# A change to a kernel

A Trainium2 kernel in raw Bass. Each change is traced through the code before it is run; then its result is given, and at the end why.

## The inputs

From the reference program:

~~~python
D_MODEL = 1024
BATCH = 1
SEQ = 256
DEPTH = 2
N_MIXERS = 2
N_REC_LAYERS = (DEPTH + 1) // 2
N_ATT_LAYERS = DEPTH // 2
EPS = 1e-6
D_RNN = D_MODEL
RG_BLOCKS = 4
RG_BW = D_RNN // RG_BLOCKS
CONV_W = 4
RG_C = 8.0
H_ATT = 16
D_QK = 64
D_V = 64
D_LAT = 128
H_IDX = 8
D_IDX = 64
TOPK_MAX = 256
Q_BLOCK = 128
ATT_SCALE = D_QK ** -0.5
IDX_W_SCALE = (H_IDX ** -0.5) * (D_IDX ** -0.5)
ATT_IN_SPLITS = [H_ATT * D_QK,
                 H_ATT * D_QK + D_LAT,
                 H_ATT * D_QK + D_LAT + H_IDX * D_IDX,
                 H_ATT * D_QK + D_LAT + H_IDX * D_IDX + D_IDX]
ATT_IN_DIM = ATT_IN_SPLITS[-1] + H_IDX
NUM_BUCKETS = 32
MAX_DISTANCE = 128
MAX_EXACT = NUM_BUCKETS // 2
D_FF = 4 * D_MODEL
DEPTH_2 = 1
GRID_W = 64
CTX_LEN = 256
D_BRANCH = D_MODEL // 2
NA_HEAD_DIM = 64
NA_HEADS = D_BRANCH // NA_HEAD_DIM
WIN_ROWS = 8
WIN_COLS = 16
Q_COLS = 16
BAND_COLS = min(Q_COLS + WIN_COLS, GRID_W)
SHORT_CONV_W = 3
CONF_CONV_W = 31
N_BRANCH = 3
NEG_INF = -1e30
def setup_inputs(seed=0):
    out = dict(first_inputs(seed))
    for name, value in second_inputs(seed + 1).items():
        if name != "x":
            out[name + "_2"] = value
    return out
def setup_inputs(seed=0):
    import zlib
    import numpy as np
    out = dict(_drawn_inputs(seed))
    spreads = {}
    factors = {'rec_b_a': 8.0,
     'rec_b_x': 8.0,
     'att_kv_norm_g': 7.488,
     'ctx_2': 2.742,
     'q_norm_g_2': 8.0,
     'k_norm_g_2': 8.0,
     'rpb_2': 52.912,
     'conv_conf_b_2': 8.0,
     'ln_conf_g_2': 5.851,
     'ln_conf_b_2': 25.811}
    for name, (base, spread) in spreads.items():
        noise = np.random.default_rng([zlib.crc32(name.encode()), seed]).standard_normal(out[name].shape)
        drawn = base * np.exp(spread * noise) if base else spread * noise
        out[name] = __import__('jax').numpy.asarray(drawn.astype(out[name].dtype))
    for name, factor in factors.items():
        out[name] = (out[name] * factor).astype(out[name].dtype)
    return out
~~~

## The kernel

This version passes the check below. Parts that the changes do not touch are left out, as marked.

~~~python
from contextlib import ExitStack
import numpy as np
import concourse.bass as bass
from concourse import mybir
ADA_AT = [[], [], [0, 1, 2, 3], [4, 5, 6, 7], [8, 9, 10, 11]]
def plan():
    p = []
    p += [("B", "w_ada_2", 0, 256 * j) for j in ADA_AT[0]]
    p += [("B", "rec_w_in", 0, 1024 + 256 * j) for j in range(4)]
    p += [("R", "rec", 0, half) for half in range(2)]
    p += [("B", "rec_w_in", 0, 256 * j) for j in range(4)]
    p += [("D", "rec_w_out", 0, j) for j in range(4)]
    p += [("B", "w_ada_2", 0, 256 * j) for j in ADA_AT[2]]
    for layer in range(2):
# ... lines 15 to 19 left out
        if layer == 0:
            p += [("B", "w_ada_2", 0, 256 * j) for j in ADA_AT[3]]
            p += [("C", "att_w_in", 0, j) for j in (0, 1)]
# ... lines 23 to 26 left out
    p += [("Q", "w_in_2", 4 * i, 512 * c) for c in (1, 2, 0) for i in (0, 1)]
# ... lines 28 to 32 left out
    for br, name in ((1, "w_out_b_2"), (0, "w_out_a_2"), (2, "w_out_c_2")):
        if br == 2:
            p += [("B", "w_in_2", 0, 5120 + 256 * i) for i in (0, 1)]
        for n in (0, 1):
            p.append(("Q", name, 0, 512 * n))
            p += [("B", "w_in_2", 0, 5632 + 1024 * br + 512 * n + 256 * i) for i in (0, 1)]
    p += [("D", "w_o_2", 0, j) for j in range(4)]
    return p
WIDTH = {"B": 2048, "D": 2048, "Q": 2048, "C": 1056, "R": 2048}
COLS = {}
def columns():
# ... lines 44 to 50 stand in the diff
    ):
        out[name] = at
        at += n
    out["end"] = at
# ... lines 55 to 59 left out
            out += flat(a)
        elif a is not None:
            out.append(a)
    return out
# ... lines 64 to 69 stand in the diff
        self.eng, self.fn, self.after, self.cost, self.dma = eng, fn, flat(after), cost, dma
        self.ways = {eng: (fn, cost)}
        self.first, self.second = eng, None
        if other is not None:
            self.second = other[0]
            self.ways[other[0]] = other[1:]
        self.name, self.prio, self.table = name, prio, table
        self.signals = False
        self.value = 0
class Ring:
    def __init__(self, items):
        self.items, self.n, self.free = list(items), 0, {}
    def take(self):
        i = self.items[self.n % len(self.items)]
        self.n += 1
        return i, self.free.get(i, [])
    def give(self, i, *handles):
        self.free[i] = flat(handles)
# ... lines 88 to 92 left out
class Queues:
# ... lines 94 to 96 left out
    def add(self, eng, fn, after=(), cost=100, dma=None, name="", prio=0, table=None,
            other=None):
        op = Op(eng, fn, after, cost, dma, name, prio + self.bias, table, other)
        self.ops.append(op)
        return op
    def order(self, rounds=8):
        ops = self.ops
        for i, o in enumerate(ops):
# ... lines 105 to 109 left out
        for _ in range(rounds):
# ... lines 111 to 123 left out
    def tails(self, chain):
        state, order = {}, []
        for root in self.ops:
            if root in state:
                continue
            stack = [(root, 0)]
# ... lines 130 to 145 left out
    def pass_(self, chain):
# ... lines 147 to 151 left out
        free = {e: 0.0 for e in queues}
# ... lines 153 to 158 left out
        for _ in range(len(ops)):
# ... lines 160 to 180 left out
            if e == "sp":
                free[e] = t + 60
                bus = max(t, bus) + cost
                o.end = bus + 2000
            else:
                free[e] = o.end = t + cost
# ... lines 187 to 193 left out
    def number(self, queues, sems):
# ... lines 195 to 199 left out
        for e, q in queues.items():
            for o in q:
                if o.dma is not None:
                    o.sem = o.dma
                    count[o.dma] = count.get(o.dma, 0) + 16
                    o.value = count[o.dma]
# ... lines 206 to 210 left out
    def write(self, e, engine, queue, sems):
        seen = {}
        for o in queue:
# ... lines 214 to 220 left out
                    engine.wait_ge(sems[s], v)
                    seen[s] = v
            last = o.fn(engine)
            if o.dma is not None:
                last.then_inc(sems[o.dma], 16)
            elif o.signals:
                last.then_inc(sems[e], 1)
def build(nc: bass.Bass, w, x, ctx, cp, gb, dbias, nbias, uk, uv, out, stop=None, dbg=0):
    F32, F32R = mybir.dt.float32, mybir.dt.float32r
    ALU, AF, AX = mybir.AluOpType, mybir.ActivationFunctionType, mybir.AxisListType
    C = columns()
    PLAN = plan()
    Q = Queues()
    NRAW, NW = 3, 4
    base = [(nc.sbuf_base + 63) // 64 * 64]
# ... lines 236 to 243 left out
    RAW = sb("RAW", [128, NRAW, 2048])
    WH = sb("WH", [128, NW, 2048], F32R)
# ... lines 246 to 250 left out
    XBh = sb("XBh", [128, 8, 256], F32R)
    XBl = sb("XBl", [128, 8, 256], F32R)
    CP = sb("CP", [128, C["end"]])
# ... lines 254 to 272 left out
    (SC, AR, ADA, CS, AB), arena = area(arena, [
        ("SC", [128, 8, 128], F32R), ("AR", [128, 256], F32), ("ADA", [128, 24, 2], F32),
        ("CS", [128, 2, 16], F32), ("AB", [128, 2, 8], F32)])
# ... lines 276 to 280 left out
    def cc(name, i=0, n=1):
        return CP[:, C[name] + i:C[name] + i + n]
    def dve(fn, after, n, kind="tt", **k):
        per = {"tt": 1.04, "cp": 0.52, "ts": 0.52, "stt": 1.04}[kind]
        fixed = {"tt": 70, "cp": 70, "ts": 130, "stt": 130}[kind]
        return Q.add("dve", fn, after, fixed + per * n, **k)
    def act(fn, after, n, ptr=False, **k):
        return Q.add("act", fn, after, 60 + 0.85 * n + (93 if ptr else 0), **k)
    def pool(fn, after, n, **k):
        return Q.add("pool", fn, after, 150 + 2.1 * n, **k)
    def pe(fn, after, cost, **k):
        return Q.add("pe", fn, after, cost, **k)
    def dma(dst, src, after, sem, nbytes, **k):
        return Q.add("sp", lambda e: e.dma_start(dst, src), after, nbytes / 360.0, dma=sem, **k)
    dma_sems = []
    def dsem(name):
        dma_sems.append(name)
        return name
    stack = ExitStack()
    PS = [stack.enter_context(nc.psum_tensor(f"ps{i}", [128, 512], F32)) for i in range(8)]
    free = {i: [] for i in range(8)}
    nh = dve(lambda e: e.memset(NH[:, :], -0.5), [], 8)
    ld_x = [dma(X[:, t, :], x[t * 128:(t + 1) * 128, :], [], dsem(f"x{t}"), 1 << 19, prio=1e8 - t * 2e7) for t in range(2)]
    ld_id = dma(CP[:, 0:128], cp[:, 0:128], [], dsem("id"), 1 << 16, prio=0.9e8)
    ld_rest = dma(CP[:, 128:C["end"]], cp[:, 128:C["end"]], [], dsem("cp"), 512 * (C["end"] - 128))
    ld_cp = [ld_id, ld_rest]
    gring = Ring([0, 1])
    gsems = [dsem("g0"), dsem("g1")]
    def load_g(i):
        s, fr = gring.take()
        return s, dma(GB[:, s, :], gb[i], fr, gsems[s], 1 << 19, prio=0 if i else 0.5e8)
    rsems = [dsem(f"raw{i}") for i in range(NRAW)]
# ... lines 313 to 315 left out
    def chunk(kind, name=None, parts=True):
# ... lines 317 to 324 left out
        ld = dma(RAW[:, r, 0:width], src, wring["read"].get(i - NRAW, []), rsems[r], 512 * width, name=f"ld{i}")
# ... lines 326 to 335 left out
        for a in range(2):
            h = width // 2
            sl = slice(a * h, (a + 1) * h)
            hi = act(lambda e, sl=sl: e.copy(WH[:, s, sl], RAW[:, r, sl]), [ld, rel], h, name=f"hi{i}",
# ... lines 340 to 356 left out
        last = None
# ... lines 358 to 376 left out
        last = after
# ... lines 378 to 416 left out
    def copyhl(dst, srcap, src_f, after, n, war=(), psum=False):
        dh, dl = dst
        hi = act(lambda e: e.copy(dh, srcap), [after, war], n,
# ... lines 420 to 425 left out
    def square_sum(src, n, scale, after, out=None):
# ... lines 427 to 444 left out
    def norm_to(xt, g, g_ld, xready, war, kdeps):
        xh, xl = xt
        used = []
        for t in range(2):
            acc, sq = [], []
            for n in range(2):
                a, o = square_sum(X[:, t, n * 512:(n + 1) * 512], 512, 1.0 / 32, [xready[t][n]])
# ... lines 452 to 455 left out
            for n in range(2):
                sl = slice(n * 512, (n + 1) * 512)
                o = dve(lambda e, sl=sl, t=t, r=r: e.scalar_tensor_tensor(
                    out=XN[:, t, sl], in0=X[:, t, sl], scalar=r, in1=GB[:, g, sl], op0=ALU.mult, op1=ALU.mult),
                    [p, g_ld, xready[t][n], xnfree[t]], 512, "stt")
# ... lines 461 to 471 left out
    def residual(last):
        out = [[None, None], [None, None]]
        for t in range(2):
            for n in range(2):
                b = 2 * t + n
                o = dve(lambda e, t=t, n=n, b=b: e.tensor_tensor(
                    X[:, t, n * 512:(n + 1) * 512], PS[b][:, :], X[:, t, n * 512:(n + 1) * 512], ALU.add),
                    [last[b]], 512)
                free[b] = [o]
                out[t][n] = o
        return out
    XA, XB = (XAh, XAl), (XBh, XBl)
    def kd():
        return {k: [] for k in range(8)}
    def finish(handles):
        so = dsem("out")
        for t in range(2):
            dma(out[t * 128:(t + 1) * 128, :], X[:, t, :], handles, so, 1 << 19, name="out")
    bring = {"r": Ring([0, 1, 2, 3, 4, 5, 6, 7])}
    def put(b, *handles):
        free[b] = flat(handles)
        if b > 5:
            tring.give(b, handles)
    def take():
# ... lines 496 to 501 stand in the diff
    a1 = act(lambda e: e.activation(TH, CV, AF.Tanh, scale=0.5), [ld_cp], 16, table="exp")
    a2 = dve(lambda e: e.scalar_tensor_tensor(out=SV, in0=TH, scalar=1.0, in1=CV, op0=ALU.add, op1=ALU.mult), [a1], 16)
    a2 = dve(lambda e: e.tensor_scalar(SV, SV, 0.5, None, ALU.mult), [a2], 16)
# ... lines 505 to 517 stand in the diff
        o = None
        for half in range(2):
            def fn(e, half=half):
                for k in range(4 * half, 4 * half + 4):
                    h, l = passes(c, k * 256, 256)
                    e.matmul(PS[b][:, 0:256], SC[:, k, :], h, start=k == 0, stop=False)
                    last = e.matmul(PS[b][:, 0:256], SC[:, k, :], l, start=False, stop=k == 7)
# ... lines 525 to 542 stand in the diff
    (XR, XC, RT, IT, STn, AT), _ = area(arena, [
        ("XR", [128, 8, 260], F32), ("XC", [128, 8, 256], F32),
        ("RT", [128, 4, 512], F32), ("IT", [128, 4, 512], F32), ("STn", [128, 4, 512], F32),
        ("AT", [128, 4, 512], F32)])
    LM = stat(16 * 5)
# ... lines 548 to 553 left out
    o1 = small(lambda e: e.tensor_scalar(NL, cc("lam", 0, 8), -1.0, None, ALU.mult), ld_cp)
    o2 = small(lambda e: e.tensor_tensor(AL, NL, cc("lam", 0, 8), ALU.max), o1)
    o3 = act(lambda e: e.activation(EX, AL, AF.Exp, scale=-1.0), [o2], 8, table="exp")
    o4 = small(lambda e: e.tensor_scalar(DN, EX, 2.0, None, ALU.add), o3)
# ... lines 558 to 560 left out
    o8 = small(lambda e: e.tensor_scalar(PO, Z2, 1.0 / 17, 1.0 / 15, ALU.mult, ALU.add), o7)
    for d in (13, 11, 9, 7, 5, 3, 1):
        o8 = small(lambda e: e.tensor_tensor(PO, PO, Z2, ALU.mult), o8)
        o8 = small(lambda e, d=d: e.tensor_scalar(PO, PO, 1.0 / d, None, ALU.add), o8)
# ... lines 565 to 567 left out
    o11 = small(lambda e: e.tensor_tensor(SP, SP, PO, ALU.add), o9, o10)
# ... lines 569 to 575 left out
    def xr_chunk(j):
        c = chunk("B", "rec_w_in")
        b, fr = take()
        last = bchunk(c, XA, b, kda, fr)
        release(c, last)
        use_a.append(last)
        ev = act(lambda e: e.copy(XR[:, 2 * j:2 * j + 2, 3:259], PS[b][:, :].rearrange("p (c s) -> p c s", c=2)),
                 [last], 512, name="xr")
        put(b, ev)
        for ch in (2 * j, 2 * j + 1):
            o = act(lambda e, ch=ch: e.activation(XC[:, ch, :], XR[:, ch, 0:256], AF.Identity, scale=cc("cw", ch), bias=cc("cb", ch)),
                    [ev, zero, ld_cp], 256, True)
            for k in range(1, 4):
                o = dve(lambda e, ch=ch, k=k: e.scalar_tensor_tensor(
                    out=XC[:, ch, :], in0=XR[:, ch, k:k + 256], scalar=cc("cw", 8 * k + ch), in1=XC[:, ch, :],
# ... lines 591 to 597 left out
    for half in range(2):
        c = chunk("R", parts=False)
        rel = []
        for bi in range(2):
            blk = 2 * half + bi
            ri_use[blk] = []
            for which in range(2):
# ... lines 605 to 617 left out
                sig[blk, which] = [act(lambda e, b=b, m=m, dst=dst, bn=bn, blk=blk: e.activation(
                    dst[:, blk, m * 256:(m + 1) * 256], PS[b][:, m * 256:(m + 1) * 256], AF.Sigmoid,
                    bias=cc(bn, 2 * blk + m)), [last, c8_ready, ld_cp], 256, True, table="sig", name="sig") for m in range(2)]
                put(b, sig[blk, which])
# ... lines 622 to 635 left out
    for blk in range(4):
        q = act(lambda e, blk=blk: e.activation(RT[:, blk, :], AT[:, blk, :], AF.Square), [ex[blk], sig[blk, 2]], 512)
        v = dve(lambda e, blk=blk: e.scalar_tensor_tensor(
            out=STn[:, blk, :], in0=RT[:, blk, :], scalar=1.0, in1=STn[:, blk, :], op0=ALU.add, op1=ALU.mult), [q], 512, "stt")
# ... lines 640 to 642 left out
        scans[blk] = [dve(lambda e, blk=blk, m=m: e.tensor_tensor_scan(
            XR[:, 2 * blk + m, 0:256], AT[:, blk, m * 256:(m + 1) * 256], IT[:, blk, m * 256:(m + 1) * 256], 0.0,
            ALU.mult, ALU.add), [u, ex[blk]], 256) for m in range(2)]
    rec_end = []
    for j in range(4):
        c = chunk("B", "rec_w_in")
        b, fr = take()
        last = bchunk(c, XA, b, kda, fr)
# ... lines 651 to 655 left out
        put(b, o)
        y = dve(lambda e, sl=sl: e.tensor_tensor(XC[:, sl, :], XR[:, sl, 0:256], XC[:, sl, :], ALU.mult), [scans[j], o], 512)
        hl = copyhl((XBh[:, sl, :], XBl[:, sl, :]), XC[:, sl, :], XC[:, sl, :], [y], 512)
        kdy[2 * j] = kdy[2 * j + 1] = hl
        rec_end.append(hl)
    bring["r"] = Ring([0, 1, 2, 3, 4, 5])
    g1 = load_g(1)
    last = {}
    dchunks([chunk("D", "rec_w_out"), chunk("D", "rec_w_out")], [0, 2], XB, kdy, True, False, last, False)
    dchunks([chunk("D", "rec_w_out"), chunk("D", "rec_w_out")], [4, 6], XB, kdy, False, True, last, True)
    use_b = [last[b] for b in range(4)]
    xready = residual(last)
    if stop == "rec":
        finish(xready)
        return run(nc, Q, stack, dma_sems)
    def mlp(layer, xready, g, xt_war, arena_war, during=None):
        kda = kd()
        norm_to(XA, g[0], g[1], xready, xt_war, kda)
        (HTh, HTl, RL, SQ), end = area(arena, [
            (f"HTh{layer}", [128, 3, 512], F32R), (f"HTl{layer}", [128, 3, 512], F32R),
            (f"RL{layer}", [128, 2, 512], F32), (f"SQ{layer}", [128, 2, 512], F32)])
        ring = Ring([0, 1, 2])
        ring.free = {i: arena_war for i in range(3)}
        tr = Ring([0, 1])
        tr.free = {i: arena_war for i in range(2)}
        ub = Ring([4, 5])
        use = []
        last = {}
        held = []
        def up(j):
            c = chunk("B", "mlp_w_up")
            b, _ = ub.take()
            o = bchunk(c, XA, b, kda, free[b])
# ... lines 689 to 693 left out
            free[b] = [r]
# ... lines 695 to 700 left out
        def down(js, hs, first, lastone):
            cs = [chunk("D", "mlp_w_down") for _ in js]
# ... lines 703 to 706 left out
            else:
                use2 = {c.i: [] for c in cs}
                for t in range(2):
                    for n in range(2):
                        b = 2 * t + n
                        for q, c in enumerate(cs):
# ... lines 713 to 723 left out
                during(j, end, arena_war)
        down([14, 15], held[14:16], False, True)
        return last, use
    for j in ADA_AT[2]:
        ada(j)
    last, use_a2 = mlp(0, xready, g1, use_a, [rec_end], None)
    xready = residual(last)
    if stop == "mlp0":
        finish(xready)
        return run(nc, Q, stack, dma_sems)
    mlp_end = [last[b] for b in range(4)]
    for j in ADA_AT[3]:
        ada(j)
    g2 = load_g(2)
    kda = kd()
    norm_to(XA, g2[0], g2[1], xready, use_a2, kda)
    (QT, QI, KI, CT, CN, UK, UV, KC, SCO, RLh, MS, BI, BM, LG, PT, QL, OL), _ = area(arena, [
# ... lines 741 to 746 left out
    ld_uk = dma(UK[:, :], uk, ar, dsem("uk"), 1 << 19)
    ld_uv = dma(UV[:, :], uv, ar, dsem("uv"), 1 << 19)
    cs = [chunk("C"), chunk("C")]
    rel = []
    kc = []
    for t in range(2):
        b, fr = take()
        items = [(cs[k // 4], (k % 4) // 2, (k % 4) * 264, k) for k in range(8)]
        o = aform(items, XA, t, b, 264, kda, [fr], True, True)
        rel.append(o)
        ev = act(lambda e, b=b, t=t: e.copy(KC[:, t, :], PS[b][:, 0:264]), [o, ar], 264)
        put(b, ev)
# ... lines 759 to 763 left out
    for t in range(2):
        acc, sq = square_sum(KC[:, t, 128:256], 128, 1.0, [kc[t]])
        r, p = rstd([acc], 1.0 / 128, [sq])
        o = dve(lambda e, t=t, r=r: e.scalar_tensor_tensor(
            out=CN[:, t, :], in0=KC[:, t, 128:256], scalar=r, in1=cc("gkv", 0, 128), op0=ALU.mult, op1=ALU.mult),
# ... lines 769 to 771 left out
        def two(e, b=b, t=t):
            e.transpose(PS[b][:, 0:128], KC[:, t, 0:128], cc("id", 0, 128))
            return e.transpose(PS[b][:, 128:256], CN[:, t, :], cc("id", 0, 128))
        tr = pe(two, [kc[t], o, fr], 220, name="tr")
        e1 = act(lambda e, b=b, t=t: e.copy(KI[:, t * 128:(t + 1) * 128], PS[b][:, 0:128]), [tr, ar], 128)
        e2 = act(lambda e, b=b, t=t: e.copy(CT[:, t * 128:(t + 1) * 128], PS[b][:, 128:256]), [tr, ar], 128)
# ... lines 778 to 780 left out
        wi.append((wt, dve(lambda e, wt=wt, t=t: e.tensor_scalar(wt, KC[:, t, 256:264], (8 ** -0.5) * (64 ** -0.5), None, ALU.mult),
                           [kc[t]], 8)))
# ... lines 783 to 822 left out
        o = dve(lambda e, a1=a1: e.tensor_tensor(SCO[:, a1 - 128:a1], SCO[:, a1 - 128:a1], cc("cmask", 0, 128), ALU.add),
                [sprev[t], ld_cp], 128)
# ... lines 825 to 832 left out
    bisems = [dsem(f"bi{i}") for i in range(4)]
# ... lines 834 to 839 left out
    def head(h):
        m, hp = h // 2, 64 * (h % 2)
        i, fr = biring.take()
        ld = dma(BI[:, i, :], dbias[h], [fr, ar], bisems[i], 1 << 17)
# ... lines 844 to 876 left out
        put(b2, adds)
        bmring.give(j, adds)
        rr = dve(lambda e: e.reciprocal(rc, sums), exs, 2)
        for t, (a0, a1) in enumerate(spans):
            norm.append(dve(lambda e, a0=a0, a1=a1, t=t: e.tensor_scalar(
                LG[:, g, a0:a1], LG[:, g, a0:a1], rc[:, t:t + 1], None, ALU.mult), [rr], a1 - a0, "ts"))
        tb, fr = tring.take()
        def trp(e):
            for n in range(3):
                last = e.transpose(PS[tb][:, n * 128:(n + 1) * 128], LG[:, g, n * 128:(n + 1) * 128], cc("id", 0, 128))
# ... lines 887 to 890 left out
        ev = act(lambda e: e.copy(PT[:, pt, :], PS[tb][:, 0:384]), [tr, fr, ar], 384)
# ... lines 892 to 896 left out
        o = pe(pv, [ev, cn, free[b3]], 650)
        ptring.give(pt, o)
        ol, fr = olring.take()
        oe = act(lambda e: e.copy(OL[:, ol, :], PS[b3][:, 0:256]), [o, fr, ar], 256)
        put(b3, oe)
        if h % 4 == 0:
            bo = otring.take()[0]
            ot["b"], ot["free"], ot["os"] = bo, free[bo], []
        bo = ot["b"]
        col = 256 * ((h % 4) // 2)
        o = pe(lambda e: e.matmul(PS[bo][hp:hp + 64, col:col + 256], UV[:, h * 64:(h + 1) * 64], OL[:, ol, :], start=True, stop=True),
               [oe, ld_uv, ot["free"]], 432)
        olring.give(ol, o)
        ot["os"].append(o)
        if h % 4 == 3:
            k = h // 4 * 2
            src = PS[bo][:, :].rearrange("p (k q) -> p k q", k=2)
            hl = copyhl((XBh[:, k:k + 2, :], XBl[:, k:k + 2, :]), src, src, ot["os"], 512, war_xb, True)
            put(bo, hl)
# ... lines 916 to 918 left out
        heads.append(head(h))
    att_end = heads[-4:]
    g3 = load_g(3)
    last = {}
    dchunks([chunk("D", "att_w_o"), chunk("D", "att_w_o")], [0, 2], XB, kdo, True, False, last, False)
    dchunks([chunk("D", "att_w_o"), chunk("D", "att_w_o")], [4, 6], XB, kdo, False, True, last, True)
    use_b = [last[b] for b in range(4)]
    xready = residual(last)
    if stop == "dsa":
        finish(xready)
        return run(nc, Q, stack, dma_sems)
    for j in ADA_AT[4]:
        ada(j)
    ab = [dve(lambda e, wch=wch: e.scalar_tensor_tensor(
        out=AB[:, wch, :], in0=ADA[:, 8:16, wch], scalar=1.0, in1=cc("g2", 0, 8), op0=ALU.add, op1=ALU.mult),
        [ada_done[j] for j in range(8)], 8) for wch in range(2)]
    shift_ready = [ada_done[j] for j in range(4)]
    kdc = kd()
    def modulated(xt, t, n, tr, b, wch, war, tile, tile_free, kdeps):
        xh, xl = xt
        es = []
        for q4 in range(4):
            k = 4 * n + q4
            es.append(act(lambda e, q4=q4, k=k: e.activation(
                tile[:, q4 * 128:(q4 + 1) * 128], PS[b][:, q4 * 128:(q4 + 1) * 128], AF.Identity,
                bias=ADA[:, k, wch:wch + 1], scale=AB[:, wch, k:k + 1]), [tr, ab, shift_ready, tile_free], 128, True))
# ... lines 945 to 947 left out
        hi = dve(lambda e: e.tensor_copy(dh, src), [es, war], 512, "cp")
        lo = dve(lambda e: e.tensor_tensor(dl, src, dh.bitcast(F32), ALU.subtract), [hi, war], 512)
        for k in range(4 * n, 4 * n + 4):
            kdeps[k].append([hi, lo])
        return [hi, lo]
    tile_ring = Ring([0, 1])
    ctx_end = []
    def during(j, end, war):
# ... lines 956 to 958 left out
        Q.bias = CB
        (CX, TB), _ = area(end, [("CX%d" % t, [128, 1024], F32), ("TB%d" % t, [128, 2, 512], F32)])
        ld = dma(CX[:, :], ctx[t * 128:(t + 1) * 128, :], [war, ctx_end], dsem(f"ctx{t}"), 1 << 19)
# ... lines 962 to 967 left out
        for n in range(2):
# ... lines 969 to 972 left out
            o = modulated(XB, t, n, tr, b, 1, use_b, TB[:, i, :], [fr, war], kdc)
            tile_ring.give(i, o)
            ctx_end.append([o, tr])
        Q.bias = 0
    last, use_a3 = mlp(1, xready, g3, use_d, [att_end], during)
    g4 = load_g(4)
    xready = residual(last)
    if stop == "mlp1":
        finish([xready, ctx_end])
        return run(nc, Q, stack, dma_sems)
    mlp_end = [[last[b] for b in range(4)], ctx_end]
    (YAh, YAl, AZ, TT, NB), at = area(arena, [
        ("YAh", [128, 4, 256], F32R), ("YAl", [128, 4, 256], F32R), ("AZ", [128, 4, 256], F32),
        ("TT", [128, 3, 512], F32), ("NB", [128, 2, 512], F32)])
    (QQ, KT, VV, LG2, P2), _ = area(at, [
        ("QQ", [128, 4, 256], F32), ("KT", [128, 4, 512], F32), ("VV", [128, 4, 512], F32),
        ("LG2", [128, 2, 512], F32), ("P2", [128, 4, 256], F32)])
    (GT, MAC, MTh, MTl), _ = area(at, [
# ... lines 991 to 993 left out
    ttring.free = {i: flat(ar) for i in range(3)}
    kda = kd()
    x1 = [None, None]
    for t in range(2):
        acc, sq = [], []
        for n in range(2):
            a, o = square_sum(X[:, t, n * 512:(n + 1) * 512], 512, 1.0 / 32, [xready[t][n]])
# ... lines 1001 to 1004 left out
        for n in range(2):
            sl = slice(n * 512, (n + 1) * 512)
            o = dve(lambda e, sl=sl, t=t, r=r: e.scalar_tensor_tensor(
                out=X[:, t, sl], in0=X[:, t, sl], scalar=r, in1=GB[:, g4[0], sl], op0=ALU.mult, op1=ALU.mult),
                [p, g4[1], xready[t]], 512, "stt")
# ... lines 1010 to 1013 left out
        x1[t] = used
        r, p = rstd(acc, None, sq)
        trs = []
        for n in range(2):
            sl = slice(n * 512, (n + 1) * 512)
            v = dve(lambda e, sl=sl, t=t, r=r: e.tensor_scalar(XN[:, t, sl], X[:, t, sl], r, None, ALU.mult),
                    [p, used, xnfree[t]], 512, "ts")
            b, tr = transposes(XN[:, t, sl], [v])
            trs.append(tr)
            i, fr = ttring.take()
            o = modulated(XA, t, n, tr, b, 0, use_a3, TT[:, i, :], fr, kda)
            ttring.give(i, o)
        xnfree[t] = trs
    x1 = [x1, xnfree[0], xnfree[1]]
    if stop == "hc":
        so = dsem("out")
        dma(out[0:128, :].rearrange("p (c s) -> p c s", c=4), XBh[:, 0:4, :].bitcast(F32), [kdc[k] for k in range(8)], so, 1 << 18)
        dma(out[128:256, :].rearrange("p (c s) -> p c s", c=4), XBh[:, 4:8, :].bitcast(F32), [kdc[k] for k in range(8)], so, 1 << 18)
        return run(nc, Q, stack, dma_sems)
    if stop == "hA":
        so = dsem("out")
        dma(out[0:128, 0:48], ADA[:, :, :].rearrange("p a b -> p (a b)"), [kdc[k] for k in range(8)]+[kda[0]], so, 1 << 18)
        dma(out[0:128, 48:64], AB[:, :, :].rearrange("p a b -> p (a b)"), [kdc[k] for k in range(8)], so, 1 << 18)
        return run(nc, Q, stack, dma_sems)
    if stop == "x1":
        finish([x1, kda[0], kda[7]])
        return run(nc, Q, stack, dma_sems)
    bring["r"] = Ring([0, 1, 2, 3])
    qg = stat()
    qg_ready = dve(lambda e: e.tensor_scalar(qg, cc("qg"), 0.125, None, ALU.mult), [ld_cp], 1)
    kt_done, vv_done, qq_done = [], {}, []
    def tokens(cs, xt, kdeps, t):
        b, fr = take()
        items = [(cs[k // 4], (k % 4) // 2, (k % 4) * 512, k) for k in range(8)]
        return b, aform(items, xt, t, b, 512, kdeps, [fr], True, True)
    def headnorm(b, o, dst, gcol, g_ready):
# ... lines 1050 to 1053 left out
        v = dve(lambda e: e.tensor_reduce(ss, tl.rearrange("p (h d) -> p h d", h=8), AX.X, ALU.add), [sq], 512)
        v2 = dve(lambda e: e.tensor_scalar(ss, ss, 1.0 / 64, 1e-6, ALU.mult, ALU.add), [v], 8)
# ... lines 1056 to 1058 left out
        put(b, v)
# ... lines 1060 to 1065 left out
    def value(b, o, s):
        e1 = act(lambda e: e.copy(VV[:, s, :], PS[b][:, :]), [o, ar], 512)
        put(b, e1)
        vv_done[s] = e1
    ck = [chunk("Q", "w_in_2"), chunk("Q", "w_in_2")]
    cv = [chunk("Q", "w_in_2"), chunk("Q", "w_in_2")]
    rk, rv = [], []
    for xt, kdeps, base_s in ((XB, kdc, 2), (XA, kda, 0)):
        for t in range(2):
# ... lines 1075 to 1077 left out
            kt_done.append(headnorm(b, o, KT[:, :, s * 128:(s + 1) * 128], cc("kg"), ld_cp))
# ... lines 1079 to 1088 left out
    cq = [chunk("Q", "w_in_2"), chunk("Q", "w_in_2")]
# ... lines 1090 to 1102 left out
    YB, YC = [(XBh[:, 4 * z:4 * z + 4, :], XBl[:, 4 * z:4 * z + 4, :]) for z in range(2)]
# ... lines 1104 to 1150 left out
    nbsem = [dsem("nb0"), dsem("nb1")]
    zpad = [dve(lambda e, i=i: e.memset(NB[:, i, 256:512], 0.0), [ar], 256) for i in range(2)]
    nbring = Ring([0, 1])
    nbring.free = {0: flat(ar), 1: flat(ar)}
# ... lines 1155 to 1157 left out
    lring.free = {0: flat(ar), 1: flat(ar)}
    abring = Ring([4, 5])
    yaf = {"b": None}
    ya_done = {}
    def nahead(h):
        m, hp = h // 2, 64 * (h % 2)
        evs = []
        for t in range(2):
            nb, fr = nbring.take()
            ld = dma(NB[:, nb, 0:256], nbias[h, t], [fr], nbsem[nb], 1 << 17)
# ... lines 1168 to 1226 left out
    yb_done, yc_done = {}, {}
# ... lines 1228 to 1238 left out
        yb_done[j] = hl
        return hl
    def conformer():
# ... lines 1242 to 1251 left out
        o = pe(mean, [[conv_u[c4] for c4 in range(4)], fr, ld_cp], 1728)
# ... lines 1253 to 1258 left out
        def var(e):
            for t in range(2):
                for c4 in range(4):
                    at = (c4 % 2) * 256 + t * 128
                    last = e.matmul(PS[b][:, 256 + 2 * t:258 + 2 * t], CV2[:, c4 // 2, at:at + 128], cc("ones", 0, 2),
# ... lines 1264 to 1267 left out
        v = dve(lambda e: e.tensor_scalar(ve, PS[b][:, 256:260].rearrange("p (t o) -> p t o", o=2)[:, :, 0], 1e-6, None, ALU.add), [o2], 2)
        p = pool(lambda e: e.tensor_tensor(rs, ve, NH[:, 0:2], ALU.pow), [v, nh], 2, name="pow")
        dg = [dve(lambda e, t=t: e.tensor_scalar(CV2[:, 0, t * 128:(t + 1) * 128], cc("id", 0, 128), rs[:, t:t + 1], 512.0,
                                                 ALU.mult, ALU.mult), [p], 128, "ts") for t in range(2)]
        lnv = []
        o3 = pe(lambda e: e.matmul(PS[b][:, 256:512], cc("ones", 0, 128), CV2[:, 0, 0:256], start=True, stop=True), [dg], 432)
        for j in range(2):
# ... lines 1275 to 1278 left out
            put(b, lnv)
            ns = [dve(lambda e, ch=ch: e.tensor_scalar(UU[:, ch, :], UU[:, ch, :], cc("lg", ch), cc("lb", ch), ALU.mult, ALU.add),
# ... lines 1281 to 1283 left out
            v = dve(lambda e, j=j, i=i: e.scalar_tensor_tensor(out=two(UU, j), in0=TT[:, i, :], scalar=1.0, in1=two(UU, j),
                                                               op0=ALU.add, op1=ALU.mult), [a], 512, "stt")
            ttring.give(i, v)
            v = dve(lambda e, j=j: e.scalar_tensor_tensor(out=two(UU, j), in0=two(UU, j), scalar=0.25, in1=two(AZ, j),
                                                          op0=ALU.mult, op1=ALU.mult), [v, cz[j]], 512, "stt")
            yc_done[j] = copyhl((two(YC[0], j), two(YC[1], j)), two(UU, j), two(UU, j), [v], 512, ctx_used)
# ... lines 1290 to 1293 left out
    nahead(2)
    shortgate(0)
    nahead(3)
    yb_last = shortgate(1)
    (CV2,), _ = area(tmp, [("CV2", [128, 2, 512], F32)])
    for h in (4, 5, 6, 7):
        nahead(h)
    if stop == "br":
        so = dsem("out")
        h = [ya_done[m] for m in range(4)] + [yb_done[j] for j in range(2)] + [yc_done[j] for j in range(2)]
        for n, ap in enumerate((YAh[:, :, :], YAl[:, :, :], YB[0], YB[1], YC[0], YC[1])):
            rr = 128 * (n % 2)
            if n // 2 == dbg:
                dma(out[rr:rr + 128, :].rearrange("p (c s) -> p c s", c=4), ap.bitcast(F32), h, so, 1 << 18)
        if dbg == 3:
            for n in range(2):
                dma(out[128 * n:128 * n + 128, :].rearrange("p (c s) -> p c s", c=2), KT[:, 2 * n:2 * n + 2, :], h, so, 1 << 18)
        if dbg == 4:
            for n in range(2):
                dma(out[128 * n:128 * n + 128, :].rearrange("p (c s) -> p c s", c=2), VV[:, 2 * n:2 * n + 2, :], h, so, 1 << 18)
        if dbg == 5:
            dma(out[0:128, :].rearrange("p (c s) -> p c s", c=4), QQ[:, :, :], h, so, 1 << 18)
            dma(out[128:256, :].rearrange("p (c s) -> p c s", c=4), AZ[:, :, :], h, so, 1 << 18)
        return run(nc, Q, stack, dma_sems)
    mac_over, mt_over, gt_over = logit_ops, pv_ops, logit_ops
    gate_use = []
    mac = {}
    mt_done = kd()
    def branch(br, name, ys, ydone, first, lastone):
        yh, yl = ys
        for n in range(2):
            c = chunk("Q", name)
            rel = []
            for i2 in range(2):
# ... lines 1328 to 1337 left out
                put(bg, th)
                q = 2 * n + i2
                if first:
                    v = dve(lambda e, i=i, b=b, q=q: e.scalar_tensor_tensor(
                        out=two(MAC, q), in0=TT[:, i, :], scalar=1.0, in1=PS[b][:, :], op0=ALU.add, op1=ALU.mult),
                        [th, last, mac_over], 512, "stt")
                    put(b, v)
                else:
                    v = dve(lambda e, i=i, b=b: e.scalar_tensor_tensor(
                        out=TT[:, i, :], in0=TT[:, i, :], scalar=1.0, in1=PS[b][:, :], op0=ALU.add, op1=ALU.mult),
                        [th, last], 512, "stt")
                    put(b, v)
                    v = dve(lambda e, i=i, q=q: e.tensor_tensor(two(MAC, q), two(MAC, q), TT[:, i, :], ALU.add), [v, mac[q]], 512)
# ... lines 1351 to 1359 left out
    branch(1, "w_out_b_2", YB, yb_done, True, False)
    branch(0, "w_out_a_2", (YAh, YAl), ya_done, False, False)
    conformer()
    branch(2, "w_out_c_2", YC, yc_done, False, True)
# ... lines 1364 to 1375 left out
    last = {}
    dchunks([chunk("D", "w_o_2"), chunk("D", "w_o_2")], [0, 2], (MTh, MTl), mt_done, True, False, last, False)
    dchunks([chunk("D", "w_o_2"), chunk("D", "w_o_2")], [4, 6], (MTh, MTl), mt_done, False, True, last, True)
    so = dsem("out")
# ... lines 1380 to 1388 left out
    return run(nc, Q, stack, dma_sems)
def run(nc, Q, stack, dma_sems):
    queues = Q.order()
    sems = {n: stack.enter_context(nc.semaphore(f"s_{n}")) for n in ["pe", "act", "dve", "pool"] + dma_sems}
    Q.number(queues, sems)
    with nc.Block() as block:
        @block.sync
        def _(e):
            Q.write("sp", e, queues["sp"], sems)
            e.wait_ge(sems["out"], Q.count["out"])
        @block.tensor
        def _(e):
            Q.write("pe", e, queues["pe"], sems)
        @block.scalar
        def _(e):
            Q.write("act", e, queues["act"], sems)
        @block.vector
        def _(e):
            Q.write("dve", e, queues["dve"], sems)
        @block.gpsimd
        def _(e):
            Q.write("pool", e, queues["pool"], sems)
    stack.close()
    return Q
def host_weights(i):
    parts = []
    for kind, name, layer, a in plan():
# ... lines 1416 to 1419 left out
        elif kind == "Q":
# ... lines 1421 to 1425 left out
        elif kind == "C":
            v = i[name][0][a * 512:(a + 1) * 512]
            m = np.concatenate([v[:, 1664:1728], v[:, 1664:1728], v[:, 1024:1152], v[:, 1728:1736]], 1).reshape(4, 128, 264)
        else:
            m = np.stack([i[n][0][2 * a + b][kk * 128:(kk + 1) * 128] for b in range(2) for n in ("rec_w_a", "rec_w_x")
                          for kk in range(2)])
        parts.append(np.ascontiguousarray(m.transpose(1, 0, 2)).reshape(-1))
    return np.concatenate(parts)
def host_constants(i):
    C = columns()
    cp = np.zeros((128, C["end"]), np.float32)
    def put(name, v):
        cp[:v.shape[0], C[name]:C[name] + v.shape[1]] = v
    def cols(v):
        return v.reshape(-1, 128).T
    put("id", np.eye(128, dtype=np.float32))
    q, s = np.arange(128)[:, None], np.arange(128)[None]
# ... lines 1443 to 1449 stand in the diff
    for n, k in (("cb", "rec_conv_b"), ("ba", "rec_b_a"), ("bx", "rec_b_x"), ("lam", "rec_lambda"), ("fb", "conv_conf_b_2"),
                 ("lg", "ln_conf_g_2"), ("lb", "ln_conf_b_2"), ("c", "c_2")):
        put(n, cols(i[k][0]))
    put("cctx", cols(i["c_ctx_2"]))
    for n, k in (("qg", "q_norm_g_2"), ("kg", "k_norm_g_2")):
        put(n, np.concatenate([i[k][0], i[k][0]])[:, None])
    put("sw", np.concatenate([cols(v) for v in i["conv_short_w_2"][0]], 1))
    put("fw", np.concatenate([cols(v) for v in i["conv_conf_w_2"][0]], 1))
    return cp
def t5_buckets(n):
    import math
    n = np.maximum(n, 0)
    large = 16 + (np.log(np.maximum(n, 1).astype(np.float32) / np.float32(16)) / np.float32(math.log(8)) * np.float32(16)).astype(np.int32)
    return np.where(n < 16, n, np.minimum(large, 31))
def host_biases(i):
    q, s = np.arange(128)[:, None], np.arange(256)[None]
    d = 128 + q - s
    db = np.where((d >= 0)[None], i["rel_bias"][t5_buckets(d)].transpose(2, 0, 1), np.float32(-1e30)).astype(np.float32)
    qq, kk = np.arange(256)[:, None], np.arange(256)[None]
    r, qc, kr, kc = qq // 64, qq % 64, kk // 64, kk % 64
    c0 = np.clip(qc - 8, 0, 48)
    ok = (kc >= c0) & (kc < c0 + 16)
    dr, dc = kr - r + 7, np.clip(kc - qc, -15, 15) + 15
    nb = np.where(ok[None], i["rpb_2"][0][:, dr, dc], np.float32(-1e30)).astype(np.float32)
    return np.ascontiguousarray(db), np.ascontiguousarray(nb.reshape(8, 2, 128, 256))
def arrays_of(i):
    i = {k: np.asarray(v) for k, v in i.items()}
    db, nb = host_biases(i)
    g = np.concatenate([i["norm_mix_g"][0:1], i["norm_mlp_g"][0:1], i["norm_mix_g"][1:2], i["norm_mlp_g"][1:2],
                        i["final_norm_g"][None]])
    return {
        "w": host_weights(i), "x": i["x"][0], "ctx": i["ctx_2"][0], "cp": host_constants(i),
        "gb": np.ascontiguousarray(np.repeat(g[:, None], 128, 1)), "dbias": db, "nbias": nb,
        "uk": np.ascontiguousarray(i["att_w_uk"][0].reshape(8, 128, 128).transpose(1, 0, 2)).reshape(128, 1024),
        "uv": np.ascontiguousarray(i["att_w_uv"][0].transpose(1, 0, 2)).reshape(128, 1024),
    }
def kernel(**inputs):
# ... lines 1487 to 1491 left out
    for name, a in arrays_of(inputs).items():
        a = np.ascontiguousarray(a)
        arrays[f"in_{name}_dram"] = a
        args[name] = nc.dram_tensor(f"in_{name}_dram", a.shape, _mybir.dt.from_np(a.dtype), kind="ExternalInput").ap()
    o = nc.dram_tensor("out_0_dram", (256, 1024), _mybir.dt.float32, kind="ExternalOutput").ap()
    build(nc, out=o, **args)
    r = _run(nc, [arrays], core_ids=[0])
    return r.results[0]["out_0_dram"].reshape(1, 256, 1024)
~~~

## The check

Each version is built for the chip and then run in the instruction-level simulator with its race detector on. The run must end, and the outputs must be finite and agree with the reference within bounds. A version can fail by a data race, a semaphore race, a deadlock, NaN or inf, wrong values, a read of memory that it has not written, or a refusal by the build. The simulator fills memory that was never written with NaN and refuses most reads of bytes that still belong to an earlier tile. The race detector takes semaphore waits and drains, with what follows from them, as order. Queue order serves between TensorE's matmuls and transposes, except in the row-tile case below; on another engine it does not order a compute instruction's write after an earlier compute instruction's read, whatever the distance. It also counts as data races, when nothing orders them, two engines on one PSUM bank and 32-partition quadrant, reads included; two matmuls from different row tiles of one tiling mode into one bank and quadrant; and two Pool instructions in which different Q7 cores both read or both write the same 16 partitions, the cores being counted from each operand's start partition. A wait on an engine's compute instruction covers its earlier compute instructions. Most reads of SBUF or PSUM bytes last written under another tensor's name are refused, padding included.

## Change 1, to the kernel above

~~~diff
--- before.py
+++ after.py
@@ -44,7 +44,7 @@
     at = 0
     out = {}
     for name, n in (
-        ("id", 128), ("cmask", 128), ("ones", 128), ("gkv", 128), ("sel", 2),
+        ("id", 128), ("cmask", 128), ("ones", 128), ("gkv", 128), ("sel", 8),
         ("g2", 8), ("bada", 48), ("cw", 32), ("cb", 8), ("ba", 8), ("bx", 8), ("lam", 8),
         ("qg", 1), ("kg", 1), ("sw", 12), ("fw", 124), ("fb", 4), ("lg", 4), ("lb", 4),
         ("c", 8), ("cctx", 8),
@@ -64,6 +64,7 @@
 CHAINED = ("pe",)
 PW = 0
 CB = 20000
+WARM = 22
 SWAP = 1e9
 class Op:
     def __init__(self, eng, fn, after, cost, dma, name, prio, table, other):
@@ -496,6 +497,11 @@
         b, _ = bring["r"].take()
         return b, free[b] if b < 6 else tring.free.get(b, [])
     zsc = dve(lambda e: e.memset(SC[:, :, :].bitcast(F32), 0.0), [], 1024)
+    for _ in range(WARM):
+        o = pe(lambda e: e.matmul(PS[5][:, :], SC[:, 0, :], SC[:, 0:4, :].rearrange("p a b -> p (a b)"), start=True, stop=True),
+           [zsc], 430, name="warm", prio=-1e7)
+        free[5] = [o]
+    warmed = free[5]
     CV = CP[:, C["c"]:C["c"] + 16]
     TH = CS[:, 0, :]
     SV = CS[:, 1, :]
@@ -505,13 +511,14 @@
     sc_ready = []
     for wch in range(2):
         s = SV[:, 8 * wch:8 * wch + 8]
-        hi = act(lambda e, s=s, wch=wch: e.copy(SC[:, :, 2 * wch], s), [a2, zsc], 8)
+        hi = act(lambda e, s=s, wch=wch: e.copy(SC[:, :, 2 * wch], s), [a2, warmed], 8)
         lo = dve(lambda e, s=s, wch=wch: e.tensor_tensor(SC[:, :, 2 * wch + 1], s, SC[:, :, 2 * wch].bitcast(F32), ALU.subtract),
-                 [hi, zsc], 8)
+                 [hi, warmed], 8)
         sc_ready += [hi, lo]
     aring = Ring([4, 5])
     ada_done = {}
-    arl = [[]]
+    arl = [[], [], []]
+    zar = dve(lambda e: e.memset(AR[:, :], 0.0), [], 256)
     def ada(j):
         c = chunk("B", "w_ada_2")
         b, _ = aring.take()
@@ -525,18 +532,24 @@
                 return last
             o = pe(fn, [c.ready[half], free[b], sc_ready, o], 8 * 109, name="ada")
         release(c, o)
-        r = act(lambda e: e.copy(AR[0:4, :], PS[b][0:4, 0:256]), [o, arl[0]], 256)
+        g, q = j // 4, j % 4
+        arl[g].append(act(lambda e: e.copy(AR[32 * q:32 * q + 4, :], PS[b][0:4, 0:256]), [o, zar, arl[g - 1] if g else None], 256))
+        free[b] = [arl[g][-1]]
+        if q < 3:
+            return
         def cols(e):
             for m in range(2):
-                last = e.matmul(PS[b][:, 256 + 2 * m:258 + 2 * m], AR[0:4, m * 128:(m + 1) * 128],
-                                CP[0:4, C["sel"]:C["sel"] + 2], start=True, stop=True)
+                last = e.matmul(PS[b][:, 256 + 8 * m:264 + 8 * m], AR[:, m * 128:(m + 1) * 128], cc("sel", 0, 8), start=True, stop=True)
             return last
-        p = pe(cols, [r], 430)
-        arl[0] = [p]
+        p = pe(cols, [arl[g], ld_cp], 430, name="cols")
+        arl[g] = [p]
         v = dve(lambda e: e.tensor_tensor(
-            ADA[:, 2 * j:2 * j + 2, :].rearrange("p a b -> p (a b)"), PS[b][:, 256:260], cc("bada", 4 * j, 4), ALU.add), [p], 4)
+            ADA[:, 8 * g:8 * g + 8, :].rearrange("p (q m) w -> p m q w", m=2),
+            PS[b][:, 256:272].rearrange("p (m q w) -> p m q w", m=2, w=2),
+            cc("bada", 16 * g, 16).rearrange("p (q m w) -> p m q w", m=2, w=2), ALU.add), [p], 16)
         free[b] = [v]
-        ada_done[j] = v
+        for k in range(4):
+            ada_done[4 * g + k] = v
     g0 = load_g(0)
     kda = kd()
     norm_to(XA, g0[0], g0[1], [[o, o] for o in ld_x], [], kda)
@@ -1443,7 +1456,11 @@
     put("cmask", np.where(s <= q, 0, -1e30).astype(np.float32))
     put("ones", np.full((128, 128), 1 / 512, np.float32))
     put("gkv", np.repeat(i["att_kv_norm_g"], 128, 0))
-    put("sel", np.array([[1, 0], [1, 0], [0, 1], [0, 1]], np.float32))
+    sel = np.zeros((128, 8), np.float32)
+    for r in range(4):
+        for k in range(4):
+            sel[32 * r + k, 2 * r + k // 2] = 1
+    put("sel", sel)
     put("g2", cols(i["norm_g_2"][0]))
     put("bada", np.repeat(cols(i["b_ada_2"][0]), 2, 1))
     put("cw", np.concatenate([cols(v) for v in i["rec_conv_w"][0]], 1))
~~~

### Trace

1. The diff in order.
- `("sel", 2)` becomes `("sel", 8)`: CP grows by 6 fp32 columns, 24 bytes per partition, and later names shift.
- `WARM = 22` is new.
- 22 matmuls into `PS[5]`, each after `[zsc]`, set `free[5]` and then `warmed`.
- `hi`/`lo` into SC wait on `warmed` instead of `zsc`.
- `arl` becomes three lists, and `zar` zeroes AR.
- `ada(j)` copies to AR partitions 32q..32q+3. Every fourth call runs `cols` with K=128 into `PS[b]` columns 256..271, and one add fills eight ADA columns.
- The host `sel` becomes 128×8.

2. `sel` width. Device and host both take offsets from `columns()`. `ld_rest` covers `CP[:, 128:C["end"]]`, so the new columns are loaded. The host array starts at zero and sets `sel[32*r+k, 2*r+k//2]`: r=0 gives rows 0,1 → column 0 and rows 2,3 → column 1; r=3 gives rows 96,97 → column 6 and 98,99 → column 7. Growth is 24 bytes, and the total cannot be formed from the printed lines.

3. Warm matmul operands. The stationary `SC[:, 0, :]` is [128,128] F32R. The moving `SC[:, 0:4, :]` is contiguous and flattens to 512. The output [128,512] fp32 is 2048 bytes, exactly one bank. `zsc` writes all of `SC[:, :, :]` under the same tensor, and each warm op waits on it. No NaN is read, and the outputs are zeros.

4. Do the warm writes damage another user of bank 5? Later users go through `free[5]`: `aring` yields 4 then 5, and `take` returns `free[b]` for b<6. That names only the last warm op. The other 21 do not depend on each other, because their after list is `[zsc]` alone. If the queue holds all 22 in code order, a wait on the last covers the earlier ones. All writes come from TensorE, one full-array position, and the Trainium skill states that matmuls start and complete in program order. The same-bank writes among themselves are therefore ordered.

5. Can the scheduler place the last warm op first? Only it has successors, so a ranking by `tails` could prefer it while the rest share `prio=-1e7`. The deciding lines of `order`, `tails` and `pass_` are left out, and so is the use of `CHAINED = ("pe",)`. If some warm ops landed late, two hazards would follow: SC being written by `hi` while a warm op reads it, and bank 5 being cleared during another use.
 The printed lines limit this. Warm ops become ready after a 1024-element memset, while the first real TensorE work needs X loaded (1<<19 bytes / 360 ≈ 1456 ns, plus 2000 ns) and normed. 22×430 = 9460 ns of filler falls mostly in that gap and the ones after it. `hi` needs `a2`, which needs `a1`, which needs `ld_cp` including `ld_rest`; that load has no raised priority and sits behind the X and gain loads at prio 1e8 to 0.5e8. Bank 5 is the sixth `take` of the ring 0..7. So even a swapped order would probably finish the warm ops before either use. Whether ScalarE's waits then cover them cannot be shown from the printed lines. This stays open as a possible race, not a demonstrated one.

6. `hi`/`lo` lost `zsc`. `hi` waits on `warmed`, and that matmul waited on `zsc`, so the order memset → matmul → copy holds by transitivity. `lo` waits on `hi` and `warmed`. Both write SC only after the named warm op.

7. AR writes. Run group 0, j=0..3: banks 4,5,4,5, and AR starts at partitions 0,32,64,96. Each act waits on `o` and `zar`. ScalarE reads `PS[b][0:4, 0:256]` after the matmuls. `free[b]` becomes that act, so j=2 in bank 4 waits for j=0's read, and j=3 in bank 5 for j=1's. The output starts are quadrant starts. The other rows of AR are zero from `zar`, written under AR's own name, so the K=128 read finds no unwritten bytes.

8. `cols` at j=3. It waits `[arl[g], ld_cp]`; `arl[0]` holds all four acts at that moment. It writes `PS[5]` columns 256..263 (m=0) and 264..271 (m=1). Could it collide with a ScalarE read of the same bank? The act for j=3 is in `arl[g]`, and j=1's is as well. Each matmul starts and stops, so clearing the bank's bits disturbs no open group; columns 0..255 are already evacuated. K=128 and N=8 in fp32 are within limits.

9. Next groups. For j=4, g=1, the act waits on `arl[0]=[p]`, so `cols` of group 0 has read AR before it is overwritten. For j=7, `arl[1]` becomes its own p; j=8 then waits on `arl[1]`. The last, j=11, has g=2 and `arl[2]` exists. For g=0 the conditional gives None, and `flat` skips it with `elif a is not None`. `ADA_AT` places 0–3, 4–7 and 8–11 together, so no group is split.

10. The add's indices. PSUM column 256+8m+2q+w pairs with ADA column 8g+2q+m, component w. The old form wrote `2*j` plus m, and with j=4g+q that is 8g+2q+m: equal. `bada` offset 16g+(2q+m)·2+w equals the old `4*j`+2m+w. Test g=1, q=2, m=1, w=0: ADA column 13, bada 26; the old form had j=6, column 13, 24+2=26. All three views have shape [128,2,4,2], three free dims, one PSUM input and one SBUF input, which VectorE allows.

11. `ada_done`. It is filled for 4g..4g+3 when the group's fourth call runs. The printed readers `ada_done[j] for j in range(8)` and `range(4)` come after all of `ADA_AT[4]`, so there is no missing key there. `free[b]=[v]` releases bank 5 only after VectorE's read; bank 4 was released by its act at q=2, which nothing in `cols` touches.

12. Weighing. The regrouped ada path closes in indices, ordering and initialised bytes. The riskiest new access is the 22 warm matmuls on SC and `PS[5]` guarded by the last handle alone; `warmed = free[5]` closes it if TensorE keeps them in code order, and the late `ld_cp` makes a swap unlikely to matter. A pass is the likelier forecast, with a data race as the alternative.

Verdict before the run: it passes the check (chance of passing: 67 in 100).

### Result

The version failed with a data race.

~~~text
RaceCondition: Single-core race (core 0)
WRITE(SC_63) without proper synchronization with prior op READ(SC_63) which is PE instruction #38, but this WRITE is only synchronized with PE instructions through #35.
Prior Instruction I-688 :  PE Matmult out=[dt.float32@ps5_set:[[512, 128], [1, 512]]] in=[dt.float32r@SC_63_set:[[1024, 128], [1, 512]], dt.float32r@SC_63_set:[[1024, 128], [1, 128]]] start_tensor_calc=True stop_tensor_calc=True tile_size=(128, 128) tile_position=(0, 0) 
Current Instruction I-7033 : ACT TensorCopy wait:S[s_dve]>=25 out=[dt.float32r@SC_63_set:[[1024, 128], [128, 8]]] in=[dt.float32@CS_66_set+16:[[32, 128], [1, 8]]]  update:S[s_act]++1
~~~

## Trying a fix

Step 5 named this fault. The prior READ, PE #38, has the warm matmul's operands, 512 moving SC columns; the WRITE is ScalarE's `hi` copy, covered only through #35. `warmed` names one warm op while others run later. Each must follow the previous one, which also protects `PS[5]`.

~~~diff
--- before.py
+++ after.py
@@ -500,5 +500,5 @@
     for _ in range(WARM):
         o = pe(lambda e: e.matmul(PS[5][:, :], SC[:, 0, :], SC[:, 0:4, :].rearrange("p a b -> p (a b)"), start=True, stop=True),
-           [zsc], 430, name="warm", prio=-1e7)
+           [zsc, free[5]], 430, name="warm", prio=-1e7)
         free[5] = [o]
     warmed = free[5]
~~~

`free[5]` starts empty and then holds the previous warm op, so the 22 matmuls form a chain. The handle in `warmed` becomes the last of them, and both SC writers and the later users of bank 5 follow all 22. No buffer or semaphore is added. The chain changes the scheduler's ranking, so an ordering fault elsewhere or one in the regrouped `ada` path could still show, but those paths traced closed. Chance of passing: 87 in 100.

The patched version passed the check.

The run confirms that ordering the warm matmuls closes the race; it was not on a chip. The patch cures the fault and keeps all 22. They can no longer be reordered among themselves, and the SC writers and later users of bank 5 now wait for all of them. "Each must follow the previous one" is stricter than the rule: `hi`, `lo` and the later users of bank 5 could instead wait on all 22 handles. "Others run later" says more than the message, which shows one read outside the wait's cover. The lines that put it there in the queue are left out. That "the chain changes the scheduler's ranking" is a guess at left-out lines. No other printed place needs mending: `arl[g]` keeps all four copies.

## Why change 1 failed

The rule comes from the check: a wait on an engine's compute instruction covers its earlier compute instructions, never its later ones. Creation order does not bind the queue, which `Q.order()` sets; only a dependency does. Before the change no warm matmul read SC, so `zsc` was enough to guard `hi` and `lo`.

On a chip the write may really overlap the read, but warm products are discarded. Damage would need a late warm matmul to hit `PS[5]` in later use, and no printed order shows that (not run).

The trace in hindsight. Step 5 found the mechanism and then argued it away with time: "So even a swapped order would probably finish the warm ops before either use." The check takes semaphore waits and drains as order, not durations, so 9460 ns of filler and a late `ld_cp` prove nothing.

Step 12 carried this on with "if TensorE keeps them in code order". Step 4 had already quoted the gap, `[zsc]` alone, and in-order completion on TensorE concerns issue order, which `Q.order()` chooses. The missing edge, the same `prio` on all 22 and a `Q.order()` that sets queue order itself were enough to rank the race first, although most of `order` and `tails` is not printed.

The other danger in step 5, a late warm op clearing bank 5 during another use, has the same missing edge; the patched version lacks it, since its chain makes `free[5]` cover all 22.

To carry over. When a loop adds ops to a reordering scheduler and keeps only the last handle, check that this op follows all the others by dependencies, as in a chain; otherwise keep every handle, as `arl[g]` does. Engine queue order helps only after the scheduler has fixed it, and estimated time is not order.
